# A change to a kernel

A Trainium2 kernel in raw Bass. Each change is traced through the code before it is run; then its result is given, and at the end why.

## The inputs

From the reference program:

~~~python
D_MODEL = 1024
BATCH = 1
SEQ = 512
DEPTH = 1
DEC_BATCH = 8
DEC_SEQ = 4
PAST_LEN = 2048
PAGE_SIZE = 128
D_MIX = D_MODEL
NSA_WIDTH = D_MIX // 2
GM_WIDTH = D_MIX - NSA_WIDTH
HEAD_DIM = 64
N_HEADS = NSA_WIDTH // HEAD_DIM
N_KV = 2
HPG = N_HEADS // N_KV
KV_WIDTH = N_KV * HEAD_DIM
L_BLK = 64
N_SEL = 16
WINDOW = 512
WIN_QBLK = 128
SEL_QBLK = 16
CMP_HIDDEN = 2 * HEAD_DIM
GM_DIM = 64
GM_GROUPS = GM_WIDTH // GM_DIM
CHUNK = 128
N_EGROUPS = 4
EXPERTS_PER_GROUP = 4
N_EXPERTS = N_EGROUPS * EXPERTS_PER_GROUP
TOP_K = 2
EXPERT_HIDDEN = 512
N_PROJ = NSA_WIDTH + 6 * KV_WIDTH + 3 * N_HEADS + 2 * GM_WIDTH
EPS = 1e-6
NEG_INF = -1e30
kernel_name = 'hymba_gmlp_nsa_hmoe_step'
~~~

The reference program's inputs, by name, type and shape:

~~~text
x_prompt: float32 [1, 512, 1024]
x_sample: float32 [8, 4, 1024]
cache_cmp_kv: float32 [1, 160, 128, 2, 2, 64]
cache_sel_kv: float32 [1, 160, 128, 2, 2, 64]
state_win_kv: float32 [1, 8, 512, 2, 2, 64]
page_table: int32 [8, 16]
norm1_g: float32 [1, 1024]
w_in: float32 [1, 1024, 2328]
pe_cmp: float32 [1, 2, 64, 64]
w_cmp1: float32 [1, 2, 4096, 128]
w_cmp2: float32 [1, 2, 128, 64]
gm_ln_g: float32 [1, 8, 64]
gm_ln_b: float32 [1, 8, 64]
w_spatial: float32 [1, 8, 128, 128]
b_spatial: float32 [1, 8, 128]
out_norm_g: float32 [1, 1024]
w_out: float32 [1, 1024, 1024]
norm2_g: float32 [1, 1024]
w_router_group: float32 [1, 1024, 4]
b_router_group: float32 [1, 4]
w_router_expert: float32 [1, 1024, 16]
b_router_expert: float32 [1, 16]
w_gate_e: float32 [1, 16, 1024, 512]
w_up_e: float32 [1, 16, 1024, 512]
w_down_e: float32 [1, 16, 512, 1024]
final_norm_g: float32 [1024]
~~~

## The kernel

This version passes the check below. Parts that the changes do not touch are left out, as marked.

~~~python
from contextlib import ExitStack
import numpy as np
import concourse.bass as bass
from concourse import mybir
F32 = mybir.dt.float32
I32 = mybir.dt.int32
U32 = mybir.dt.uint32
ALU = mybir.AluOpType
ACT = mybir.ActivationFunctionType
AX = mybir.AxisListType.X
P = 128
D = 1024
KD = D // P
SEQ = 512
NB, NT = 8, 4
NS = NB * NT
TOK = SEQ + NS
PT = SEQ // P
TILES = PT + 1
# ... lines 20 to 39 left out
E, EH = 16, 512
FE = EH // P
CAP = 128
MIDDLE_CAP = 96
LIGHT_CAP = 64
TINY_CAP = 32
FIXED = 2
CAPS = (64, 128, 96, 32, 96, 64, 128, 64, 128, 64, 96, 64, 96, 96, 64, 64)
FULL, HEAVY, PLAIN = (sum(c >= least for c in CAPS[FIXED:]) for least in (CAP, MIDDLE_CAP, LIGHT_CAP))
PASSES = 1 + -(-(TOK - TINY_CAP) // CAP)
EPS = 1e-6
def cap_of(n):
    return CAPS[n] if n < E else CAP
# ... lines 53 to 63 left out
C_ID, C_ONE, C_TRI, C_IE = 0, 128, 256, 384
# ... lines 65 to 82 left out
C_ND = C_WB + WIN
# ... lines 84 to 134 left out
    earlier = (i[None, :] < i[:, None]).astype(np.float32).reshape(1, -1)
    return c, alibi, np.repeat(earlier, P, 0)
def hybrid_layer(nc, t, o):
    scratch_h2 = nc.dram_tensor("h2_rows", (TOK, D), F32, kind="Internal").ap()
    scratch_x3 = nc.dram_tensor("x3_rows", (TOK + CAP, D), F32, kind="Internal").ap()
    with ExitStack() as ctx:
# ... lines 141 to 143 left out
        def sem(name):
            if name not in sems:
                sems[name] = ctx.enter_context(nc.semaphore(name))
            return sems[name]
# ... lines 148 to 151 left out
        kwT = sb("kwT", [P, TOK])
# ... lines 153 to 157 left out
        cst = sb("cst", [P, C_ND])
# ... lines 159 to 170 left out
        rt = sb("rt", [P, 512])
        ints = sb("ints", [P, 96], I32)
        slots = qbd[:, :, :].rearrange("p b n -> p (b n)")
        slot_tokens = slots[:, 0:PASSES * E].bitcast(I32)
# ... lines 175 to 180 stand in the diff
        def vcs(b):
            r = 32 + 32 * (b // HALF)
            return kvn[r:r + 32, PT, P * (b % HALF):P * (b % HALF) + P]
        ps = ctx.enter_context(nc.psum_tensor("ps", [P, 8, 512], F32))
        pb = [ps[:, i, :] for i in range(8)]
        ident = cst[:, C_ID:C_ID + P]
        ones = cst[:, C_ONE:C_ONE + P]
        xT = xr[:, 0:KD * TOK].rearrange("p (k n) -> p k n", k=KD)
        sq = [(ugr, vnr)[k // 4][:, (k % 4) * TOK:(k % 4 + 1) * TOK] for k in range(KD)]
# ... lines 190 to 192 left out
        rtok = rt[:, 352:352 + TILES]
        rsq = rt[:, 357:357 + TILES]
# ... lines 195 to 228 left out
        h2 = [tabs[:, 1024 * (1 + k):1024 * (2 + k)] for k in range(2)]
# ... lines 230 to 238 left out
        xe = [ugr[:, 1024 * k:1024 * (k + 1)] for k in range(2)]
        xeT = [vnr[:, 1024 * k:1024 * (k + 1)].rearrange("p (c n) -> p c n", c=KD) for k in range(2)]
# ... lines 241 to 258 left out
        up_spare = (kvf[:, 0:SLOT // 2], cst[:, C_HS:C_HS + SLOT // 2])
# ... lines 260 to 266 left out
        found_rows = work[:, 0:E]
# ... lines 268 to 271 left out
        rank = work[:, 1040:1040 + E - FIXED]
        caps = vcp[:, 0:E]
        excess = work[:, 1072:1072 + E]
        in_place = work[:, 1088:1088 + E - FIXED]
        counts = pb[6][:, E * TILES:E * TILES + E]
        over_shift = work[:, 1104:1264].rearrange("p (i k e) -> p i k e", k=2, i=TILES)
        over_by = work[:, 1264:1274]
        expert_at = ints[:, 32:32 + E - FIXED]
        SPREAD = ((0, 0), (0, 1), (1, 0), (1, 1), (4, 0), (4, 1), (2, 0), (2, 1), (3, 0), (3, 1))
        SUMMED = [[SPREAD.index((i, n)) + 1 for n in range(2)] for i in range(TILES)]
# ... lines 282 to 286 left out
        token_row = work[:, 0:TOK]
        rows_of_last = cst[:, C_SL:C_SL + TOK]
        down_slots = ([ring[:, 0, D * f:D * f + D] for f in range(FE)], [ring[:, 1, D * f:D * f + D] for f in range(FE)],
                      [work[:, D:2 * D], work[:, 2 * D:3 * D], xr[:, SLOT:SLOT + D], cst[:, C_HS:C_HS + D]])
# ... lines 291 to 295 left out
        def y_to(n):
            if n in (E - 2, E - 1):
                at = LIGHT_CAP * (E - 1 - n)
                return y_last[at:at + LIGHT_CAP, :]
            return ye[n % 2][0:cap_of(n), :]
        def same_kind(n):
            return cap_of(n) == cap_of(n - 1) or {cap_of(n), cap_of(n - 1)} == {LIGHT_CAP, TINY_CAP}
        def after(eng, name, value):
            if not isinstance(value, int) or value > 0:
                eng.wait_ge(sem(name), value)
# ... lines 306 to 309 left out
        def expert_units(b, first, eng, last, ahead=None):
# ... lines 311 to 338 left out
        def load_pages(eng, numbers, table, dst, name, part=slice(0, 256)):
            for j, page in enumerate(numbers):
                eng.dma_start(dst[:, 256 * j + part.start:256 * j + part.stop],
                              table[bass.ds(page, 1), :, part].rearrange("o p n -> (o p) n")).then_inc(sem(name), 16)
# ... lines 343 to 360 left out
        ORDER = (0, 1, 2, PT, 3)
        block = ctx.enter_context(nc.Block())
        @block.sync
        def _(sp):
# ... lines 365 to 455 left out
            def gate_in_turn(e, n):
                after(sp, "g_mm", n - 2)
                load(gate_slots[n % 3], slab("w_gate", e), "wg_in%d" % (n % 3))
# ... lines 459 to 461 left out
            def up_in_turn(e, n):
# ... lines 463 to 469 left out
                after(sp, "u_mm", {2: 0, 3: 0, 4: 1}.get(n, n - 2))
# ... lines 471 to 478 left out
            def down(e, n, par, turn):
                after(sp, "y_mm", 2 * n)
                load(ring[:, WD[par], :], slab("w_down", e), "wd_in%d" % par)
            gate_in_turn(0, 0)
# ... lines 483 to 485 left out
            sp.wait_ge(sem("osamp_mm"), 1)
            up_in_turn(1, 1)
# ... lines 488 to 505 stand in the diff
                if n == FIXED + 1:
                    up_in_turn(placed[n], n)
            def down_in_turn(n):
                after(sp, "y_mm", 2 * n - 4)
                if n == E - 1:
                    for f in range(FE):
                        load(down_slots[n % 3][f], slab("w_down", placed[n])[:, D * f:D * f + D], "wd_last%d" % f)
                    return
                if n % 3 < 2:
                    load(ring[:, n % 3, :], slab("w_down", placed[n]), "wd_in%d" % (n % 3))
                    return
                for f in range(FE - 1 if n == FIXED else 0, FE):
                    if n == FIXED:
                        sp.wait_ge(sem("u_mm"), 2)
                    load(down_slots[2][f], slab("w_down", placed[n])[:, D * f:D * f + D], "wd_in2")
            for n in range(FIXED + 1, E):
                if n == E - 1:
                    down_in_turn(n - 1)
                if n == FIXED + 2:
                    up_in_turn(placed[n], n)
# ... lines 526 to 557 left out
        def _(te):
            def mm(out, lhsT, rhs, start=True, stop=True):
                return nc.tensor.matmul(out, lhsT, rhs, start=start, stop=stop)
# ... lines 561 to 569 left out
            def compress(s, between=None):
                last = s == 3
# ... lines 572 to 663 left out
            def importance(hf):
# ... lines 665 to 667 left out
                nc.tensor.transpose(pb[STREAM][0:32, 0:128], small[:, 96:128], ident).then_inc(sem("imp_mm"), 1)
            def window_turned(hf):
# ... lines 670 to 674 left out
                nc.tensor.transpose(pb[SMALL][0:32, 0:128], pwin[:, WIN:WINW], ident).then_inc(sem("win_turned"), 1)
# ... lines 676 to 686 left out
            def selected_turned(hf, m):
# ... lines 688 to 693 left out
                if m == 3:
                    nc.tensor.transpose(pb[SMALL][0:32, 0:128], psel[:, PAST:SELW], ident).then_inc(sem("sel_turned"), 1)
# ... lines 696 to 743 left out
            def compressed_turned(c):
                te.wait_ge(sem("pcp_ready"), c + 1)
                nc.tensor.transpose(pb[7][:, 128:256], xc, ident).then_inc(sem("pct_mm"), 1)
# ... lines 747 to 881 left out
            def out_product(r, n):
# ... lines 883 to 889 left out
                if i == PT:
                    for k in range(KD):
                        for q in range(4):
                            ins = mm(pb[5][NS * q:NS * q + NS, 0:256], mixT[r % 2][:, k, 0:NS],
                                     wo[:, k, 256 * q:256 * q + 256], k == 0, k == KD - 1)
                            if k == KD - 1 and q % 2:
                                ins.then_inc(sem("out_mm"), 1)
# ... lines 897 to 905 left out
                ins.then_inc(sem("out_mm"), 1)
# ... lines 907 to 928 left out
            def rows_in_columns(r, h):
                i = ORDER[r]
# ... lines 931 to 936 left out
                for k in range(4):
                    ins = nc.tensor.transpose(pb[2 + h][:, P * k:P * k + rows],
                                              x2[0:rows, i, W * h + P * k:W * h + P * k + P], ident[0:rows, 0:rows])
                ins.then_inc(sem("x2_turned"), 1)
            def router_parts(r):
                rows = ROWS[ORDER[r]]
# ... lines 943 to 945 left out
                else:
                    te.wait_ge(sem("part_out"), r)
                for m in range(KD // 4):
                    for q in range(4):
                        ins = mm(pb[7][32 * q:32 * q + 32, 0:rows], wrg[:, 4 * m + q, :], h2T[:, 4 * m + q, 0:rows],
                                 m == 0, m == KD // 4 - 1)
# ... lines 952 to 958 stand in the diff
            run = rt[:, 268:284]
            def positions(r):
                after(te, "in_slot", r)
                if r == PT:
                    mm(pb[6][:, E * r:E * r + 2 * E].rearrange("p (k e) -> p k e", e=E), ones,
                       run[:, None, :].to_broadcast([P, 2, E]), True, False)
# ... lines 965 to 981 stand in the diff
                    rows = ROWS[ORDER[r]]
                    for k in range(2):
                        ins = mm(pb[7][0:CAP, 128:128 + E], in_slot[0:rows, r, k, 0:CAP],
                                 slot_of[0:rows, r, k, 1, :], r == 0 and k == 0, r == PT and k == 1)
                ins.then_inc(sem("slot_mm"), 1)
# ... lines 987 to 1006 left out
            for hh in range(H):
                for hf in range(2):
                    at = C_SO + (hf * H + hh) * NS
                    ins = mm(pb[3][0:NS, 64 * hh:64 * hh + 64], cst[:, at:at + NS], osm[:, hf, :], hf == 0, hf == 1)
# ... lines 1011 to 1029 left out
            out_product(3, 0)
            rows_in_columns(2, 0)
            rows_in_columns(2, 1)
# ... lines 1033 to 1043 stand in the diff
                te.wait_ge(sem("xe_in%d" % par), 16 * (turn + 1))
                after(te, "xt_ready", 2 * n)
                for k in range(KD):
                    ins = nc.tensor.transpose(pb[k // 4][:, P * (k % 4):P * (k % 4) + cap],
                                              xe[par][0:cap, P * k:P * k + P], ident[0:cap, 0:cap])
                ins.then_inc(sem("xt_mm"), 1)
# ... lines 1050 to 1056 left out
            def gate_up(e, n, par, turn, light_done=None, cap=CAP, in_turn=False):
                te.wait_ge(sem("xt_ready"), 2 * n + 2)
                if light_done is None:
                    after(te, "h_ready", n)
                else:
                    te.wait_ge(sem("hl_ready"), light_done)
                for bank, done in ((2, "g_mm"), (3, "u_mm")):
# ... lines 1064 to 1095 left out
            def light_gate_up(n):
                te.wait_ge(sem("xt_ready"), 2 * n + 2)
# ... lines 1098 to 1143 left out
            def middle_gate_up(n):
                te.wait_ge(sem("xt_ready"), 2 * n + 2)
# ... lines 1146 to 1188 left out
            def tiny_gate_up(n):
                te.wait_ge(sem("xt_ready"), 2 * n + 2)
# ... lines 1191 to 1207 left out
            def tiny_turned(n):
# ... lines 1209 to 1211 left out
                nc.tensor.transpose(pb[5 + 2 * (n % 2)][:, 0:P], h_tiny, ident).then_inc(sem("hl_turned"), 1)
# ... lines 1213 to 1222 left out
            def turn_of(n):
                rows_turned(n, n, n % 2, n // 2, cap_of(n))
            def first_of(n):
# ... lines 1226 to 1231 left out
                else:
                    gate_up(n, n, n % 2, n // 2, split_before(n) if n and is_split(n - 1) else None, cap_of(n), True)
            def last_of(n):
# ... lines 1235 to 1237 left out
                    light_down(n)
                elif is_split(n):
# ... lines 1240 to 1246 stand in the diff
            light_turned(0)
            first_of(1)
            turn_of(2)
            last_of(0)
            te.wait_ge(sem("flag_ready"), 1)
            for n in range(2, E - 1):
                first_of(n)
                turn_of(n + 1)
# ... lines 1255 to 1264 left out
            more = te.value_load(ints[0:1, 80:81], min_val=0, max_val=1)
# ... lines 1266 to 1302 left out
        def _(act):
# ... lines 1304 to 1374 left out
            def importance(hf):
                act.wait_ge(sem("imp_mm"), hf + 1)
                nc.scalar.copy(ptc[hf], pb[STREAM][0:32, 0:128]).then_inc(sem("ptc_out"), 1)
# ... lines 1378 to 1385 left out
            def window_turned(hf):
                act.wait_ge(sem("win_turned"), hf + 1)
                nc.scalar.copy(pwin[:, 0:WIN], pb[STREAM][:, :])
                nc.scalar.copy(ptcw, pb[SMALL][0:32, 0:128]).then_inc(sem("ptw_out"), 1)
# ... lines 1390 to 1393 left out
            def selected_turned(hf, m):
                act.wait_ge(sem("sel_turned"), 5 * hf + m + 1)
                nc.scalar.copy(psel[:, 512 * m:512 * m + 512], pb[STREAM][:, :]).then_inc(sem("pts_out"), 1)
                if m == 3:
                    act.wait_ge(sem("sel_turned"), 5 * hf + 5)
                    nc.scalar.copy(ptcs, pb[SMALL][0:32, 0:128]).then_inc(sem("pts_out"), 1)
# ... lines 1400 to 1415 left out
            def compressed_out(c):
                act.wait_ge(sem("pcv_mm"), c + 1)
                for k in range(2):
                    nc.scalar.copy(ov[:, 2 * c + k, :], pb[7 - k][:, :]).then_inc(sem("pcv_ready"), 1)
            def exponentials(s):
# ... lines 1421 to 1426 left out
                for h in hs:
                    for g in range(G):
# ... lines 1429 to 1431 left out
                        A(v, v, ACT.Exp, scale=-1.0, bias=rt[:, 160 + u % 32:161 + u % 32],
                          accum_out=rt[:, total:total + 1]).then_inc(sem("probs"), 1)
                        u += 1
            def probs_out(s):
# ... lines 1436 to 1440 left out
                nc.scalar.copy(pts[s % 2][:, 0, 0:n], pb[4][:, 0:n]).then_inc(sem("pt_out0"), 1)
            def results_out(pair, s):
                act.wait_ge(sem("pv_mm"), s + 1)
                after(act, "o_turned", pair - 1)
                nc.scalar.copy(oT[pair % 2], pb[6][:, :]).then_inc(sem("oT_ready"), 1)
# ... lines 1446 to 1450 left out
            nc.scalar.copy(peb[:, :], pb[7][:, 500:502]).then_inc(sem("peb_ready"), 1)
# ... lines 1452 to 1488 left out
            def gated_square(i):
                after(act, "mix_sq", i)
                A(vcp[0:ROWS[i], :], ug[0:ROWS[i], i, :], ACT.Square,
                  accum_out=rt[0:ROWS[i], 362 + i:363 + i]).then_inc(sem("mix_sq"), 1)
            def mix_square(i, junk):
                act.wait_ge(sem("mix_sq"), TILES + ORDER.index(i))
                A(junk, ov[0:ROWS[i], i, :], ACT.Square, accum_out=rt[0:ROWS[i], 367 + i:368 + i]).then_inc(sem("mix_sq"), 1)
# ... lines 1496 to 1498 left out
            def mixed(r):
                rows = ROWS[ORDER[r]]
                act.wait_ge(sem("mix_used"), r + 1)
                if r >= 2:
                    act.wait_ge(sem("out_mm"), 2 * (r - 1))
# ... lines 1504 to 1516 left out
            def normed(r):
# ... lines 1518 to 1520 left out
                act.wait_ge(sem("h2_ready"), 2 * r + 1)
                A(h2[r % 2][0:rows, :], h2[r % 2][0:rows, :], ACT.Copy, scale=small[0:rows, 48 + i:49 + i]
                  ).then_inc(sem("h2_ready"), 1)
# ... lines 1524 to 1553 left out
            nc.scalar.copy(ov[0:NS, PT, :], pb[3][0:NS, :]).then_inc(sem("osamp_out"), 1)
# ... lines 1555 to 1580 left out
            A(rt[:, 284:304], rt[:, 284:304], ACT.Exp).then_inc(sem("rt_exp"), 1)
            A(rt[:, 304:309], rt[:, 304:309], ACT.Exp).then_inc(sem("rt_exp"), 1)
            def rows_out(n):
                par = n % 2
# ... lines 1585 to 1590 stand in the diff
                par = n % 2
                act.wait_ge(sem("g_mm"), n + 1)
                after(act, "h_ready", n - 1)
                cap = cap_of(n)
                if cap == TINY_CAP:
                    A(sg_tiny, pb[2][:, 0:128], ACT.Silu).then_inc(sem("silu"), 1)
                    return
                if cap == LIGHT_CAP:
                    A(sg_light, pb[2][:, 0:256], ACT.Silu).then_inc(sem("silu"), 1)
                    return
                if cap == MIDDLE_CAP:
                    A(sg_middle, pb[2][:, 0:384], ACT.Silu).then_inc(sem("silu"), 1)
                    return
                A(sg[par][:, :, 0:cap], pb[2][:, :].rearrange("p (f n) -> p f n", f=FE)[:, :, 0:cap], ACT.Silu).then_inc(sem("silu"), 1)
            def y_out(n):
                act.wait_ge(sem("y_mm"), 2 * n + 1)
                if n not in (E - 2, E - 1):
                    after(act, "y_added", 16 * adds_to(n - 1))
                cap = cap_of(n)
                par = n % 2
                if cap == TINY_CAP:
# ... lines 1612 to 1624 left out
                A(y_to(n)[:, 0:512], pb[4 + 2 * par][0:cap, :], ACT.Copy, scale=slot_w[0:cap, n:n + 1]).then_inc(sem("y_out0"), 1)
# ... lines 1626 to 1666 left out
        def _(dve):
            V = nc.vector
            chain = [0]
            def link(ins):
                chain[0] += 1
                ins.then_inc(sem("dve_step"), 1)
                dve.wait_ge(sem("dve_step"), chain[0])
# ... lines 1674 to 1796 left out
            def small_scores(hf):
# ... lines 1798 to 1804 left out
                ttr(pc, out[:, 0:32], cst[:, C_SB:C_SB + BLKS], mc).then_inc(sem("cmp_biased"), 1)
# ... lines 1806 to 1817 left out
            def importance(hf):
# ... lines 1819 to 1827 left out
                if hf == 1:
                    V.tensor_tensor(penalty, penalty, cst[:, C_BL:C_BL + BLKS], ALU.add).then_inc(sem("penalty_ready"), 1)
# ... lines 1830 to 1868 left out
            def bias(s):
# ... lines 1870 to 1877 left out
                for h in hs:
                    for g in range(G):
                        at = (h - hs[0]) * n
                        ttr(prob[s % 3][:, g, at:at + n], pb[g][:, at:at + n], distance[:, SEQ - n:SEQ],
                            rt[:, 160 + u % 32:161 + u % 32], 2.0 ** -(HPG * g + h)).then_inc(sem("biased"), 1)
# ... lines 1883 to 1994 left out
            empty_row = rt[:, 505:506]
# ... lines 1996 to 1998 left out
            oh = rt[:, 188:268].rearrange("p (i e) -> p i e", e=E)
            run = rt[:, 268:284]
# ... lines 2001 to 2007 left out
            nowhere = work[0:CAP, 2544:2544 + E]
# ... lines 2009 to 2026 left out
            def residual(r, n):
# ... lines 2028 to 2032 left out
                dve.wait_ge(sem("out_mm"), 2 * r + n + 1)
# ... lines 2034 to 2054 left out
            def parts_out(r):
                rows = ROWS[ORDER[r]]
                dve.wait_ge(sem("logit_mm"), 2 * r + 1)
                V.tensor_copy(part_logits[r % 2][:, 0:rows], pb[7][:, 0:rows]).then_inc(sem("part_out"), 1)
            def chosen_of(r):
# ... lines 2060 to 2063 left out
                dve.wait_ge(sem("logit_mm"), 2 * r + 2)
# ... lines 2065 to 2070 left out
                link(V.tensor_tensor(le.rearrange("p (g e) -> p g e", g=4), lg[:, 8:24].rearrange("p (g e) -> p g e", g=4),
                                     mask4[:, :, None].to_broadcast([P, 4, 4]), ALU.add))
# ... lines 2073 to 2077 left out
                if rows < P:
                    link(V.memset(oh[:, r, :], 0.0))
                V.tensor_scalar(oh[0:rows, r, :], turned16[0:rows, :], 0.5 * BIG, None, ALU.is_gt
# ... lines 2081 to 2084 left out
                link(V.tensor_tensor(chosen[:, r, 1, :], oh[:, r, :], chosen[:, r, 0, :], ALU.subtract))
                V.tensor_scalar(slot_of[:, r, :, 0, :], chosen[:, r, :, :], token[:, i:i + 1], None, ALU.mult)
                link(V.tensor_scalar(ge[:, r, :], lg[:, 0:4], gmax[:, 0:1], None, ALU.subtract))
            def placed(r):
                dve.wait_ge(sem("pos_mm"), r + 1)
                link(V.tensor_tensor(prod, chosen[:, r, :, :],
                                     pb[6][:, None, E * r:E * r + E].to_broadcast([P, 2, E]), ALU.mult))
                if r == 0:
                    link(V.tensor_copy(run, oh[:, 0, :]))
                elif r < PT:
                    link(V.tensor_tensor(run, run, oh[:, r, :], ALU.add))
                link(V.tensor_reduce(pos[:, r, :], prod, AX, ALU.add))
                slots_of(r)
            def slots_of(r):
                rows = ROWS[ORDER[r]]
# ... lines 2100 to 2105 stand in the diff
            norm_of(0)
            residual(1, 0)
            columns_out(0)
# ... lines 2109 to 2114 left out
            placed(0)
# ... lines 2116 to 2122 left out
            placed(1)
# ... lines 2124 to 2127 left out
            columns_out(3)
            placed(2)
            parts_out(3)
# ... lines 2131 to 2141 stand in the diff
                V.tensor_scalar(nowhere[:, 0:cols], found, 0.0, empty_row[0:CAP, :], ALU.is_equal, ALU.mult
                                ).then_inc(sem("nowhere"), 1)
                dve.wait_ge(sem("nowhere"), step)
# ... lines 2145 to 2161 stand in the diff
                                     count_key[:, :, None].to_broadcast([P, n, n]), ALU.is_gt))
                link(V.tensor_reduce(rank, heavier, AX, ALU.add))
            def experts_ranked():
                n = E - FIXED
                link(V.tensor_tensor(placing, rank[:, None, :].to_broadcast([P, n, n]),
                                     cst[:, C_SX:C_SX + n][:, :, None].to_broadcast([P, n, n]), ALU.is_equal))
                link(V.tensor_tensor(picked, placing,
                                     cst[:, C_IE + FIXED:C_IE + E][:, None, :].to_broadcast([P, n, n]), ALU.mult))
                link(V.tensor_reduce(in_place, picked, AX, ALU.add))
                V.tensor_copy(expert_at, in_place).then_inc(sem("experts_placed"), 1)
            def in_order(table):
                n = E - FIXED
                link(V.tensor_tensor(picked, placing, table[:, None, FIXED:E].to_broadcast([P, n, n]), ALU.mult))
                link(V.tensor_reduce(in_place, picked, AX, ALU.add))
            def placed_tables():
                in_order(found_rows)
                link(V.tensor_scalar(nowhere[:, 0:E - FIXED], in_place, 0.0, empty_row, ALU.is_equal, ALU.mult))
# ... lines 2179 to 2185 stand in the diff
                for q in range(4):
                    V.tensor_copy(slot_w_rest[32 * q:32 * q + 32, :], slot_w[64:96, 0:E])
                    V.tensor_copy(slot_w_low[32 * q:32 * q + 32, :], slot_w[0:32, 0:E])
                V.tensor_copy(slot_w_high[64:128, :], slot_w[0:64, 0:E]).then_inc(sem("slots_ready"), 1)
            def overflow_flag():
                top = rt[:, 511:512]
                for n in range(FIXED):
                    link(V.memset(caps[:, n:n + 1], float(CAPS[n])))
                link(V.tensor_scalar(caps[:, FIXED:E], rank, PLAIN - 0.5, float(LIGHT_CAP - TINY_CAP), ALU.is_lt, ALU.mult))
                for kinds, more_places in ((HEAVY, MIDDLE_CAP - LIGHT_CAP), (FULL, CAP - MIDDLE_CAP)):
                    link(V.tensor_scalar(count_key, rank, kinds - 0.5, float(more_places), ALU.is_lt, ALU.mult))
                    link(V.tensor_tensor(caps[:, FIXED:E], caps[:, FIXED:E], count_key, ALU.add))
                link(V.tensor_scalar(caps[:, FIXED:E], caps[:, FIXED:E], float(TINY_CAP), None, ALU.add))
                link(V.tensor_tensor(excess, counts, caps, ALU.subtract))
                link(V.tensor_reduce(top, excess, AX, ALU.max))
# ... lines 2201 to 2209 stand in the diff
            link(V.tensor_scalar(w1c, ex2, 1.0, None, ALU.add))
            link(V.reciprocal(w1c, w1c))
            link(V.tensor_tensor(wk[:, :, 0], w1c, gsum, ALU.mult))
# ... lines 2213 to 2225 stand in the diff
                dve.wait_ge(sem("silu"), n + 1)
                cap = cap_of(n)
                if cap < CAP:
                    after(dve, "hl_turned", split_before(n if same_kind(n) else n - 1))
                    if cap == TINY_CAP:
                        ins = V.tensor_tensor(h_tiny, sg_tiny, pb[3][:, 0:128], ALU.mult)
                    elif cap == LIGHT_CAP:
# ... lines 2233 to 2237 left out
                after(dve, "y_mm", 2 if n == 1 else 2 * n - 2)
                V.tensor_tensor(he[par][:, :, 0:cap], sg[par][:, :, 0:cap], pb[3][:, :].rearrange("p (f n) -> p f n", f=FE)[:, :, 0:cap], ALU.mult
# ... lines 2240 to 2250 left out
            def y_out(n):
# ... lines 2252 to 2254 left out
                cap = cap_of(n)
# ... lines 2256 to 2262 left out
                if cap == MIDDLE_CAP:
# ... lines 2264 to 2270 left out
                if cap == LIGHT_CAP:
                    V.tensor_scalar(y_to(n)[:, 512:1024], pb[4 + 2 * par][64:64 + LIGHT_CAP, :],
                                    slot_w_high[64:64 + LIGHT_CAP, n:n + 1], None, ALU.mult).then_inc(sem("y_out1"), 1)
                    return
                V.tensor_scalar(y_to(n)[:, 512:1024], pb[5 + 2 * par][0:cap, :], slot_w[0:cap, n:n + 1], None, ALU.mult
                                ).then_inc(sem("y_out1"), 1)
            def last_expert_rows():
# ... lines 2278 to 2280 left out
                V.tensor_copy(last_slot[0:LIGHT_CAP, :], slot_tokens[0:LIGHT_CAP, E - 1:E])
                link(V.tensor_copy(last_slot[LIGHT_CAP:2 * LIGHT_CAP, :], slot_tokens[0:LIGHT_CAP, E - 2:E - 1]))
                V.tensor_scalar(rows_of_last, token_row, last_slot, None, ALU.is_equal
# ... lines 2284 to 2290 stand in the diff
                for n in range(E * b, E * b + E - 1):
                    rows_out(n + 1)
# ... lines 2293 to 2307 left out
            more = dve.value_load(ints[0:1, 80:81], min_val=0, max_val=1)
# ... lines 2309 to 2359 left out
            with dve.Else():
# ... lines 2361 to 2365 left out
                for b in range(1, PASSES):
# ... lines 2367 to 2370 left out
                    ins.then_inc(sem("nowhere"), 1)
                    dve.wait_ge(sem("nowhere"), 2 * b)
# ... lines 2373 to 2382 left out
        def _(po):
            def store(dst, src, name, n=16):
                po.dma_start(dst, src).then_inc(sem(name), 16)
            nc.gpsimd.iota(ints[:, 20:25], pattern=[[P, TILES]], base=0, channel_multiplier=1).then_inc(sem("iota"), 1)
# ... lines 2387 to 2423 left out
            nc.gpsimd.tensor_tensor(psel[:, 0:PAST].rearrange("p (b l) -> p b l", b=BLKS),
                                    penalty[:, :, None].to_broadcast([P, BLKS, L]),
                                    cst[:, C_OF:C_OF + L][:, None, :].to_broadcast([P, BLKS, L]), ALU.add
                                    ).then_inc(sem("penalty_spread"), 1)
            po.wait_ge(sem("attn_done"), 1)
            nc.gpsimd.iota(slot_row_i, pattern=[[1, CAP]], base=1, channel_multiplier=0).then_inc(sem("iota"), 1)
            nc.gpsimd.iota(token_row_i, pattern=[[1, TOK]], base=0, channel_multiplier=0).then_inc(sem("iota"), 1)
            def raw_rows_stored(r):
                i = ORDER[r]
                rows = ROWS[i]
                po.wait_ge(sem("x2_ready"), 2 * r + 2)
                po.dma_start(scratch_x3[i * P:i * P + rows, :], x2[0:rows, i, :]).then_inc(sem("x2_out"), 16)
            def times_vector(r):
                i = ORDER[r]
# ... lines 2438 to 2443 stand in the diff
                ins.then_inc(sem("h2_ready"), 1)
            def rows_stored(r):
                i = ORDER[r]
                rows = ROWS[i]
# ... lines 2448 to 2453 stand in the diff
                raw_rows_stored(r)
                rows_stored(r)
            po.wait_ge(sem("mix_used"), TILES)
            for k in range(2):
                nc.gpsimd.memset(xe[k], 0.0).then_inc(sem("iota"), 1)
            po.wait_ge(sem("iota"), 5)
            po.dma_start(scratch_x3[TOK:TOK + CAP, :], xe[0][0:CAP, :]).then_inc(sem("x2_out"), 16)
            times_vector(PT)
            rows_stored(PT)
            raw_rows_stored(PT)
# ... lines 2464 to 2470 stand in the diff
                    po.wait_ge(sem("slots_ready"), 2)
                cap = cap_of(n)
                po.indirect_dma_start(xe[n % 2][0:cap, :], None, scratch_h2,
                                      bass.IndirectOffsetOnAxis(slot_tokens[0:cap, n:n + 1].bitcast(U32), 0),
                                      bounds_check=last_token, oob_is_err=False).then_inc(sem("xe_in%d" % (n % 2)), 16)
            def added(n):
                po.wait_ge(sem("y_out0"), n + 1)
                po.wait_ge(sem("y_out1"), n + 1)
                if n == 0:
                    po.wait_ge(sem("x2_out"), 16 * (TILES + 1))
                after(po, "y_added", 16 * adds_to(n))
                cap = cap_of(n)
# ... lines 2483 to 2489 stand in the diff
                    gathered(n)
                    added(n - 3)
# ... lines 2492 to 2497 left out
            more = po.value_load(ints[0:1, 80:81], min_val=0, max_val=1)
# ... lines 2499 to 2515 left out
    consts, alibi, earlier = constants()
# ... lines 2517 to 2563 left out
~~~

## The check

Each version is built for the chip and then run in the instruction-level simulator with its race detector on. The run must end, and the outputs must be finite and agree with the reference within bounds. A version can fail by a data race, a semaphore race, a deadlock, NaN or inf, wrong values, a read of memory that it has not written, or a refusal by the build. The simulator fills memory that was never written with NaN and refuses most reads of bytes that still belong to an earlier tile.

## Change 1, to the kernel above

~~~diff
--- before.py
+++ after.py
@@ -175,6 +175,8 @@
         slot_w = slots[:, PASSES * E:2 * PASSES * E]
         slot_row = kcs[:, 0:CAP]
         slot_row_i = kcs[:, P:P + CAP].bitcast(I32)
+        first_here = rt[:, 372:372 + LIGHT_CAP]
+        first_found = ints[:, 28:29]
         in_slot = qT[:, :, :].rearrange("p i n -> p (i n)")[:, 0:2 * TILES * P].rearrange("p (i k n) -> p i k n", i=TILES, k=2)
         slot_of = ksT[:, 0:320].rearrange("p (i k v e) -> p i k v e", k=2, i=TILES, v=2)
         chosen = ksT[:, 320:480].rearrange("p (i k e) -> p i k e", k=2, i=TILES)
@@ -488,18 +490,18 @@
             sp.wait_ge(sem("mix_used"), ORDER.index(PT) + 1)
             for n in range(2):
                 load(gf[n], t["gf"][:, W * n:W * n + W].to_broadcast([P, W]), "vectors_in")
-            sp.wait_ge(sem("out_mm"), 2 * TILES)
+            sp.wait_ge(sem("logit_mm"), 2 * PT)
             gate_in_turn(1, 1)
             sp.wait_ge(sem("x2_out"), 16 * (TILES + 1))
             sp.wait_ge(sem("experts_placed"), 1)
             def expert_of(n):
                 return sp.value_load(expert_at[0:1, n - FIXED:n - FIXED + 1], min_val=0, max_val=E - 1)
             placed = {FIXED: expert_of(FIXED)}
-            sp.wait_ge(sem("xe_in0"), 16)
-            gate_in_turn(placed[2], 2)
             sp.wait_ge(sem("logit_mm"), 2 * TILES - 1)
             for k in range(2):
                 sp.wait_ge(sem("h2_out%d" % k), 16 * (3 - k))
+            gate_in_turn(placed[2], 2)
+            sp.wait_ge(sem("xt_mm"), 1)
             up_in_turn(placed[2], 2)
             for n in range(FIXED + 1, E):
                 placed[n] = expert_of(n)
@@ -952,7 +954,7 @@
                 ins.then_inc(sem("logit_mm"), 1)
             def router_sum(r):
                 rows = ROWS[ORDER[r]]
-                te.wait_ge(sem("part_out"), r + 1)
+                te.wait_ge(sem("part_out"), r + 1 if r < PT else r + 2)
                 after(te, "logit_out", r)
                 mm(pb[7][0:rows, 256:280], part_logits[r % 2][:, 0:rows], quarter_sum).then_inc(sem("logit_mm"), 1)
             oh = rt[:, 188:268].rearrange("p (i e) -> p i e", e=E)
@@ -965,17 +967,16 @@
                 elif r:
                     mm(pb[6][:, E * r:E * r + E], ones, run, True, False)
                 te.wait_ge(sem("onehot_ready"), r + 1)
-                ins = mm(pb[6][:, E * r:E * r + E], cst[:, C_TRI:C_TRI + P], oh[:, r, :], r == 0, r < PT)
+                mm(pb[6][:, E * r:E * r + E], cst[:, C_TRI:C_TRI + P], oh[:, r, :], r == 0, r < PT).then_inc(sem("pos_mm"), 1)
                 if r == PT:
-                    ins = mm(pb[6][:, E * TILES:E * TILES + E], ones, oh[:, r, :], False, True)
-                ins.then_inc(sem("pos_mm"), 1)
+                    mm(pb[6][:, E * TILES:E * TILES + E], ones, oh[:, r, :], False, True).then_inc(sem("pos_mm"), 1)
             def tokens_in_slots(r, first=0):
-                te.wait_ge(sem("in_slot"), first + r + 1)
+                te.wait_ge(sem("in_slot"), first + r + (2 if first or r == PT else 1))
                 rows = ROWS[ORDER[r]]
                 for k in range(2):
                     ins = mm(pb[1][0:CAP, 0:E], in_slot[0:rows, r, k, 0:CAP],
-                             slot_of[0:rows, r, k, 0, :], r == 0 and k == 0, r == PT and k == 1)
-                if r == PT:
+                             slot_of[0:rows, r, k, 0, :], r == 0 and k == 0, r >= PT - 1 and k == 1)
+                if r == PT or r == PT - 1 and not first:
                     ins.then_inc(sem("slot_mm"), 1)
             def weights_in_slots():
                 for r in range(TILES):
@@ -1033,11 +1034,24 @@
             positions(1)
             out_product(4, 0)
             out_product(4, 1)
+            tokens_in_slots(3)
             rows_in_columns(4, 1)
             router_parts(4)
-            tokens_in_slots(3)
             router_sum(4)
+            def first_rows_gathered():
+                te.wait_ge(sem("xe_in0"), 16)
+                for k in range(KD):
+                    mm(pb[0][:, LIGHT_CAP * k:LIGHT_CAP * (k + 1)], xe[0][0:LIGHT_CAP, P * k:P * k + P],
+                       ident[0:LIGHT_CAP, 0:LIGHT_CAP], k == 0, False)
+            def first_rows_here():
+                te.wait_ge(sem("h2_ready"), 2 * TILES)
+                te.wait_ge(sem("in_slot"), TILES)
+                for k in range(KD):
+                    ins = mm(pb[0][:, LIGHT_CAP * k:LIGHT_CAP * (k + 1)], h2[0][:, P * k:P * k + P], first_here, False, k == KD - 1)
+                ins.then_inc(sem("xt_mm"), 1)
             positions(4)
+            first_rows_gathered()
+            first_rows_here()
             tokens_in_slots(4)
             te.wait_ge(sem("weights_ready"), 2)
             def rows_turned(e, n, par, turn, cap=CAP):
@@ -1240,7 +1254,6 @@
                     middle_down(n)
                 else:
                     down(n, n, n % 2, n // 2, cap_of(n), True)
-            turn_of(0)
             first_of(0)
             turn_of(1)
             weights_in_slots()
@@ -1585,6 +1598,10 @@
                 act.wait_ge(sem("xt_mm"), n + 1)
                 after(act, "u_mm", n - 1)
                 cap = cap_of(n)
+                if n == 0:
+                    nc.scalar.copy(xeT[0][:, 0:4, 0:cap], pb[0][:, 0:4 * cap].rearrange("p (k n) -> p k n", k=4)
+                                   ).then_inc(sem("xt_ready"), 1)
+                    return
                 nc.scalar.copy(xeT[par][:, 0:4, 0:cap], pb[0][:, :].rearrange("p (k n) -> p k n", k=4)[:, :, 0:cap]
                                ).then_inc(sem("xt_ready"), 1)
             def silu(n):
@@ -2100,6 +2117,16 @@
                 V.tensor_tensor(in_slot[0:rows, r, :, 0:CAP], slot_row[0:rows, None, :].to_broadcast([rows, 2, CAP]),
                                 pos[0:rows, r, :, None].to_broadcast([rows, 2, CAP]), ALU.is_equal
                                 ).then_inc(sem("in_slot"), 1)
+            def first_earlier():
+                dve.wait_ge(sem("slot_mm"), 1)
+                link(V.tensor_scalar(nowhere[:, 0:1], pb[1][0:CAP, 0:1], 0.0, empty_row[0:CAP, :], ALU.is_equal, ALU.mult))
+                V.scalar_tensor_tensor(out=first_found, in0=nowhere[:, 0:1], scalar=-1.0, in1=pb[1][0:CAP, 0:1],
+                                       op0=ALU.add, op1=ALU.add).then_inc(sem("part_out"), 1)
+            def first_last():
+                dve.wait_ge(sem("pos_mm"), TILES)
+                V.scalar_tensor_tensor(out=first_here, in0=slot_row[:, 0:LIGHT_CAP], scalar=pb[6][:, E * PT:E * PT + 1],
+                                       in1=oh[:, PT, 0:1].to_broadcast([P, LIGHT_CAP]), op0=ALU.is_equal, op1=ALU.mult
+                                       ).then_inc(sem("in_slot"), 1)
             residual(0, 0)
             residual(0, 1)
             routing_prepared()
@@ -2131,11 +2158,13 @@
             chosen_of(3)
             placed(3)
             residual(4, 1)
+            first_earlier()
             columns_out(4)
             norm_of(4)
             parts_out(4)
             chosen_of(4)
             dve.sem_inc(sem("weights_ready"), 1)
+            first_last()
             placed(4)
             def tokens_from(found, dst, step):
                 cap, cols = found.shape
@@ -2145,17 +2174,18 @@
                 V.scalar_tensor_tensor(out=dst, in0=nowhere[:, 0:cols], scalar=-1.0, in1=found,
                                        op0=ALU.add, op1=ALU.add).then_inc(sem("slots_ready"), 1)
             def token_table(b):
-                dve.wait_ge(sem("slot_mm"), 2 * b + 1)
+                dve.wait_ge(sem("slot_mm"), 2 * b + 2)
                 tokens_from(pb[1][0:CAP, 0:E], slot_tokens[0:CAP, E * b:E * b + E], 2 * b + 1)
             def weight_table(b):
-                dve.wait_ge(sem("slot_mm"), 2 * b + 2)
+                dve.wait_ge(sem("slot_mm"), 2 * b + 3)
                 V.tensor_copy(slot_w[0:CAP, E * b:E * b + E], pb[7][0:CAP, 128:128 + E]).then_inc(sem("slots_ready"), 1)
             def fixed_tokens():
-                dve.wait_ge(sem("slot_mm"), 1)
+                dve.wait_ge(sem("slot_mm"), 2)
                 tokens_from(pb[1][0:CAP, 0:FIXED], slot_tokens[0:CAP, 0:FIXED], 1)
                 link(V.tensor_copy(found_rows, pb[1][:, 0:E]))
             def experts_weighed():
                 n = E - FIXED
+                dve.wait_ge(sem("pos_mm"), TILES + 1)
                 link(V.scalar_tensor_tensor(out=count_key, in0=cst[:, C_IE + FIXED:C_IE + E], scalar=-1.0 / 32,
                                             in1=counts[:, FIXED:E], op0=ALU.mult, op1=ALU.add))
                 link(V.tensor_tensor(heavier, count_key[:, None, :].to_broadcast([P, n, n]),
@@ -2179,7 +2209,7 @@
                 V.scalar_tensor_tensor(out=slot_tokens[:, FIXED:E], in0=nowhere[:, 0:E - FIXED], scalar=-1.0, in1=in_place,
                                        op0=ALU.add, op1=ALU.add).then_inc(sem("slots_ready"), 1)
             def placed_weights():
-                dve.wait_ge(sem("slot_mm"), 2)
+                dve.wait_ge(sem("slot_mm"), 3)
                 in_order(pb[7][:, 128:128 + E])
                 link(V.tensor_copy(slot_w[:, 0:FIXED], pb[7][:, 128:128 + FIXED]))
                 link(V.tensor_copy(slot_w[:, FIXED:E], in_place))
@@ -2201,9 +2231,21 @@
                 link(V.tensor_scalar(top, top, 0.5, None, ALU.is_gt))
                 V.tensor_copy(ints[:, 80:81], top).then_inc(sem("flag_ready"), 1)
                 dve.wait_ge(sem("flag_ready"), 1)
+            def rows_out(n):
+                par = n % 2
+                dve.wait_ge(sem("xt_mm"), n + 1)
+                after(dve, "u_mm", n - 1)
+                cap = cap_of(n)
+                if n == 0:
+                    V.tensor_copy(xeT[0][:, 4:8, 0:cap], pb[0][:, 4 * cap:8 * cap].rearrange("p (k n) -> p k n", k=4)
+                                  ).then_inc(sem("xt_ready"), 1)
+                    return
+                V.tensor_copy(xeT[par][:, 4:8, 0:cap], pb[1][:, :].rearrange("p (k n) -> p k n", k=4)[:, :, 0:cap]
+                              ).then_inc(sem("xt_ready"), 1)
             experts_weighed()
+            rows_out(0)
+            experts_ranked()
             fixed_tokens()
-            experts_ranked()
             dve.wait_ge(sem("rt_exp"), 2)
             link(V.tensor_reduce(gsum, ge, AX, ALU.add))
             link(V.reciprocal(gsum, gsum))
@@ -2213,13 +2255,6 @@
             link(V.tensor_tensor(wk[:, :, 1], wk[:, :, 0], ex2, ALU.mult))
             V.tensor_tensor(slot_of[:, :, :, 1, :], chosen, wk[:, :, :, None].to_broadcast([P, TILES, 2, E]), ALU.mult
                             ).then_inc(sem("weights_ready"), 1)
-            def rows_out(n):
-                par = n % 2
-                dve.wait_ge(sem("xt_mm"), n + 1)
-                after(dve, "u_mm", n - 1)
-                cap = cap_of(n)
-                V.tensor_copy(xeT[par][:, 4:8, 0:cap], pb[1][:, :].rearrange("p (k n) -> p k n", k=4)[:, :, 0:cap]
-                              ).then_inc(sem("xt_ready"), 1)
             def multiplied(n):
                 par = n % 2
                 dve.wait_ge(sem("u_mm"), n + 1)
@@ -2284,7 +2319,8 @@
                                 ).then_inc(sem("last_rows"), 1)
                 dve.wait_ge(sem("last_rows"), 2)
             def experts(b):
-                rows_out(E * b)
+                if b:
+                    rows_out(E * b)
                 if b == 0:
                     placed_tables()
                     overflow_flag()
@@ -2438,6 +2474,8 @@
                 rows = ROWS[i]
                 after(po, "h2_out%d" % (r % 2), 16 * (r // 2))
                 for n in range(2):
+                    if r == PT and n == 1:
+                        first_gathered()
                     po.wait_ge(sem("x2_ready"), 2 * r + n + 1)
                     ins = nc.gpsimd.tensor_tensor(h2[r % 2][0:rows, W * n:W * n + W], x2[0:rows, i, W * n:W * n + W],
                                                   g2[0:rows, W * n:W * n + W], ALU.mult)
@@ -2448,6 +2486,15 @@
                 po.wait_ge(sem("h2_ready"), 2 * r + 2)
                 po.dma_start(scratch_h2[i * P:i * P + rows, :], h2[r % 2][0:rows, :]
                              ).then_inc(sem("h2_out%d" % (r % 2)), 16)
+            last_token = po.to_reg(TOK - 1)
+            def first_gathered():
+                po.wait_ge(sem("part_out"), PT + 1)
+                po.wait_ge(sem("x2_out"), 16 * TILES)
+                for k in range(2):
+                    po.wait_ge(sem("h2_out%d" % k), 32)
+                po.indirect_dma_start(xe[0][0:LIGHT_CAP, :], None, scratch_h2,
+                                      bass.IndirectOffsetOnAxis(first_found[0:LIGHT_CAP, :].bitcast(U32), 0),
+                                      bounds_check=last_token, oob_is_err=False).then_inc(sem("xe_in0"), 16)
             po.wait_ge(sem("vectors_in"), 48)
             for r in range(PT):
                 times_vector(r)
@@ -2464,7 +2511,6 @@
             for k in range(2):
                 po.wait_ge(sem("h2_out%d" % k), 16 * (3 - k))
             po.wait_ge(sem("slots_ready"), 1)
-            last_token = po.to_reg(TOK - 1)
             def gathered(n):
                 after(po, "xt_mm", n - 1)
                 if n == FIXED:
@@ -2483,7 +2529,8 @@
                 po.indirect_dma_start(scratch_x3, bass.IndirectOffsetOnAxis(slot_tokens[0:cap, n:n + 1].bitcast(U32), 0),
                                       ye[n % 2][0:cap, :], None, compute_op=ALU.add, bounds_check=last_token, oob_is_err=False).then_inc(sem("y_added"), 16)
             def experts(b):
-                gathered(E * b)
+                if b:
+                    gathered(E * b)
                 gathered(E * b + 1)
                 gathered(E * b + 2)
                 for n in range(E * b + 3, E * b + E):
~~~

### Trace

1. The hunks, in order.
- Two new views: `first_here = rt[:, 372:436]` and `first_found = ints[:, 28:29]`.
- SP: `gate_in_turn(1, 1)` now waits on `logit_mm` 8; gate 2 moves behind the `h2_out` waits; up 2 waits on `xt_mm` 1.
- TE `router_sum`: round 4 waits on `part_out` 6.
- TE `positions`: round 4 increments `pos_mm` twice.
- TE `tokens_in_slots`: new `in_slot` values, one extra `slot_mm` at r = 3.
- TE order: `tokens_in_slots(3)` moves earlier; two new matmul groups write `pb[0]`; `turn_of(0)` is removed.
- ACT `rows_out(0)` reads `pb[0][:, 0:256]`.
- DVE: `first_earlier` and `first_last` are new; the `slot_mm` waits rise by one; `experts_weighed` waits on `pos_mm` 6.
- DVE `rows_out` moves up; for n = 0 it reads `pb[0][:, 256:512]`.
- Pool: `first_gathered` gathers into `xe[0][0:64]`; `last_token` moves up; `gathered(0)` is dropped.

2. Is `part_out` still unambiguous? All increments come from the DVE: `parts_out(0..3)` give 1 to 4, `first_earlier` gives 5, `parts_out(4)` gives 6. `router_parts(4)` waits for 4, `first_gathered` for `PT + 1` = 5, `router_sum(4)` for 6. Each value names one writer.

3. `pos_mm`, `in_slot` and `slot_mm`.
- `pos_mm`: rounds 0 to 3 give 1 to 4; round 4 gives 5 for the positions and 6 for the counts. `first_last` and `placed(4)` wait for 5; `experts_weighed` waits for 6.
- `in_slot`: `placed(0..3)` give 1 to 4, `first_last` gives 5, `placed(4)` gives 6. `first_rows_here` waits for 5 and `tokens_in_slots(4)` for 0 + 4 + 2 = 6. `positions(4)` waits for 4.
- `slot_mm`: r = 3 gives 1, r = 4 gives 2, `weights_in_slots` gives 3. `first_earlier` waits for 1, `fixed_tokens` for 2, `placed_weights` for 3, `token_table(1)` for 4.

The counts agree.

4. Cycles of waits. `first_gathered` needs `x2_out` 16·5 = 80: four `raw_rows_stored` and the zero store, all issued earlier on Pool, with `raw_rows_stored(PT)` issued only afterwards. It needs `h2_out0` and `h2_out1` at 32: rounds 0 and 2, rounds 1 and 3. `first_earlier` needs `tokens_in_slots(3)`, which needs `placed(3)`, earlier on the DVE. `times_vector(4)` blocks on `part_out` 5 before its second half, and `first_earlier` stands before `norm_of(4)`, so `h2_ready` can still reach 10. The printed waits form no cycle.

5. Who writes `xe[0]` before it is read? The memset zeroes it, Pool waits on `iota` 5, and the zero store reads it. `x2_out` 80 holds the gather until that read has landed. TE reads it after `xe_in0` 16. Skipped indices leave zeros, which add nothing. `rows_turned(2)` waits for 16·2 = 32, the gather of expert 2, as before.

6. The accumulation in `pb[0]`. Only k = 0 of `first_rows_gathered` starts a group. It clears the bits of the bank on all four quadrants, since `xe[0][0:64, 128k:128k+128]` gives 128 output partitions. k = 1 to 7 overwrite columns 64 to 511. `first_rows_here` then adds `h2[0]ᵀ · first_here` on set bits. ORDER[4] = 3 is a 128-row tile held in `h2[4 % 2]`. The arithmetic holds.

7. `pb[1]` around `first_earlier`. It reads `pb[1][0:128, 0:1]` after `slot_mm` 1. `tokens_in_slots(4)` writes that bank after `in_slot` 6, which follows on the DVE. `rows_in_columns` writes banks 2 and 3. Each new DVE instruction has one PSUM tensor input. This one closes on `in_slot` 6.

8. `pb[6]` around `first_last`. The increment to 5 now sits on the `C_TRI` matmul, and the counts matmul into columns 80 to 95 of the same bank follows at once. `first_last` reads column 64 as a pointer scalar and `placed(4)` reads columns 64 to 79, both after `pos_mm` 5 only. Before the change the single increment sat on the last matmul. A TE write and a DVE read of bank 6, all quadrants, are now unordered. The columns are disjoint, but the Trainium skill, "PSUM — Partial Sum Buffer", states that two engines on one bank and quadrant collide whether or not they touch the same bytes. This is a bank conflict.

9. The two readers of `pb[0]`. `first_rows_here` ends with `then_inc(sem("xt_mm"), 1)`, value 1.
- ACT: `act.wait_ge(sem("xt_mm"), n + 1)`, then `after(act, "u_mm", -1)`, which emits nothing, then the copy from `pb[0][:, 0:4 * cap]`, columns 0 to 255.
- DVE: the same two waits, then the copy from `pb[0][:, 4 * cap:8 * cap]`, columns 256 to 511.

Both span partitions 0 to 127 of bank 0. For n ≥ 1 ACT reads `pb[0]` and the DVE reads `pb[1]`, so the passing code kept the two engines on separate banks. Does anything order them for n = 0? Before its copy the DVE runs `placed(4)` and `experts_weighed`, which wait on `pos_mm` and `dve_step`, both independent of ACT's copy. The wait on `rt_exp` 2 comes after the copy, and those exponentials precede ACT's `rows_out` definition. ACT's calling lines are left out, but its function holds no wait on `xt_ready`. The same skill page counts a ScalarE read against a VectorE read as a collision, at disjoint columns too. Both are released by one increment, so this is a second unordered pair.

10. Remaining places.
- `turn_of(0)` took away its `xe_in0` wait, now in `first_rows_gathered`, and its `xt_mm` increment, now in `first_rows_here`. `turn_of(1)` rewrites banks 0 and 1 after `xt_ready` 2, which covers both copies. `fixed_tokens` now follows DVE `rows_out(0)` and reads `pb[1]`; `turn_of(1)` also waits on `xe_in1`, whose gather waits on `slots_ready` 1 from `tokens_from`. The trailing `found_rows` copy comes after that increment, as it did before, but formerly `xt_ready` 2 followed it and now precedes it. `turn_of(1)` writes `pb[1]` with no printed wait on that copy: a third candidate race.
- `gathered(2)` waits on `xt_mm` 1, after TE has read `xe[0]`.
- `first_here` starts at 372, just past the `367 + i` columns; other users of 372 to 435 are left out.
- What `gate_slots` and the up slots alias is left out, so the SP moves cannot be judged.

11. Weighing. The semaphore counts agree, no cycle appears, and the new operands are legal. Three pairs lack an order. First met is bank 6: the counts matmul against `first_last` and `placed(4)`. Next is bank 0, read by ACT and DVE on the same `xt_mm` value. Last is the `found_rows` read of `pb[1][:, 0:16]` against the transposes of `turn_of(1)`, which overlap in bytes, a read against a write. The missing orders do not depend on the schedule. The forecast is a data race on PSUM.

Verdict before the run: it fails with a data race (chance of passing: 14 in 100).

### Result

The version failed with a data race.

~~~text
PsumBankConflict: PSUM bank conflict (core 0): DVE READ(ps) and the earlier PE WRITE(ps) both use PSUM bank 6, partitions 0-31, and nothing orders them: the earlier instruction is PE instruction #1635 and engine DVE is only synchronized with PE instructions through #1634.
Prior Instruction I-4597 :  PE Matmult out=[dt.float32@ps_set+3152:[[4096, 128], [1, 16]]] in=[dt.float32@rt_set+252:[[512, 128], [1, 16]], dt.float32@cst_set+128:[[2576, 128], [1, 128]]] start_tensor_calc=False stop_tensor_calc=True tile_size=(128, 128) tile_position=(0, 0)  update:S[pos_mm]++1
Current Instruction I-9458 : DVE TensorScalarPtr wait:S[pos_mm]>=5 out=[dt.float32@rt_set+372:[[512, 128], [1, 64]]] in=[dt.float32@kcs_set:[[256, 128], [1, 64]], dt.float32@ps_set+3136:[[4096, 128], [1, 1]], dt.float32@rt_set+252:[[512, 128], [0, 64]]] op0=AluOpType.is_equal reverse0=False op1=AluOpType.mult reverse1=False apply_transpose=False is_tensor_scalar_addr=False is_scalar_tensor_tensor=True is_tensor_tensor_scan=False negate_second_output=False  update:S[in_slot]++1
~~~

## Trying a fix

Step 8 found this fault: PE #1635 is the counts matmul, `ps` 3152 being bank 6 column 80, while `first_last` waits on `pos_mm` 5, reached by #1634, the `C_TRI` matmul. One round-4 increment on the counts matmul orders `first_last` and `placed(4)` alike. The same slip in step 9, bank 0, needs a wait too.

~~~diff
--- before.py
+++ after.py
@@ -968,7 +968,8 @@
                     mm(pb[6][:, E * r:E * r + E], ones, run, True, False)
                 te.wait_ge(sem("onehot_ready"), r + 1)
-                mm(pb[6][:, E * r:E * r + E], cst[:, C_TRI:C_TRI + P], oh[:, r, :], r == 0, r < PT).then_inc(sem("pos_mm"), 1)
+                ins = mm(pb[6][:, E * r:E * r + E], cst[:, C_TRI:C_TRI + P], oh[:, r, :], r == 0, r < PT)
                 if r == PT:
-                    mm(pb[6][:, E * TILES:E * TILES + E], ones, oh[:, r, :], False, True).then_inc(sem("pos_mm"), 1)
+                    ins = mm(pb[6][:, E * TILES:E * TILES + E], ones, oh[:, r, :], False, True)
+                ins.then_inc(sem("pos_mm"), 1)
             def tokens_in_slots(r, first=0):
                 te.wait_ge(sem("in_slot"), first + r + (2 if first or r == PT else 1))
@@ -1600,4 +1601,5 @@
                 cap = cap_of(n)
                 if n == 0:
+                    act.wait_ge(sem("xt_ready"), 1)
                     nc.scalar.copy(xeT[0][:, 0:4, 0:cap], pb[0][:, 0:4 * cap].rearrange("p (k n) -> p k n", k=4)
                                    ).then_inc(sem("xt_ready"), 1)
@@ -2186,5 +2188,4 @@
             def experts_weighed():
                 n = E - FIXED
-                dve.wait_ge(sem("pos_mm"), TILES + 1)
                 link(V.scalar_tensor_tensor(out=count_key, in0=cst[:, C_IE + FIXED:C_IE + E], scalar=-1.0 / 32,
                                             in1=counts[:, FIXED:E], op0=ALU.mult, op1=ALU.add))
~~~

`pos_mm` ends at 5, after both matmuls, so the wait for 6 goes. ACT now copies from bank 0 only after the DVE's copy has raised `xt_ready` to 1; the DVE reaches that copy without needing ACT's, so no cycle appears. The `found_rows` copy precedes the DVE's printed increment behind `weights_ready` 2, which TE awaits before `turn_of(1)`. The remaining risk is in left-out aliases of `rt` columns 372 to 435 and the SP slots. Passing is likelier than not. Chance of passing: 76 in 100.

The patched version stopped with an error in the simulator.

~~~text
RuntimeError: I-4618: start=False matmul into ps outside an open accumulation group in that PSUM bank (none started, already stopped, or the data belongs to another group): missing start=True?
~~~

### A second try, on top of the first

The first fault is gone, and another that it hid now shows. The message names a `start=False` matmul in a closed group. Counting TE instructions from the counts matmul I-4597: one wait, eight matmuls, two waits, eight matmuls and one wait make I-4618 likely the first matmul of `tokens_in_slots(4)`. The change set `r >= PT - 1 and k == 1`, so round 3 stops the `pb[1]` group for `first_earlier`, and round 4 adds to it without a start. The overflow passes have the same slip. A bare start would drop rounds 0 to 3. The early sum can stay closed if round 4 opens a fresh group over all five rounds, whose `in_slot` operands must persist anyway for `weights_in_slots`. Overflow passes should stop only at round 4. This closes each sum before its reader.

~~~diff
--- before.py
+++ after.py
@@ -974,8 +974,10 @@
             def tokens_in_slots(r, first=0):
                 te.wait_ge(sem("in_slot"), first + r + (2 if first or r == PT else 1))
-                rows = ROWS[ORDER[r]]
-                for k in range(2):
-                    ins = mm(pb[1][0:CAP, 0:E], in_slot[0:rows, r, k, 0:CAP],
-                             slot_of[0:rows, r, k, 0, :], r == 0 and k == 0, r >= PT - 1 and k == 1)
+                closes = r == PT or r == PT - 1 and not first
+                for m in (range(TILES) if r == PT and not first else (r,)):
+                    rows = ROWS[ORDER[m]]
+                    for k in range(2):
+                        ins = mm(pb[1][0:CAP, 0:E], in_slot[0:rows, m, k, 0:CAP],
+                                 slot_of[0:rows, m, k, 0, :], m == 0 and k == 0, closes and m == r and k == 1)
                 if r == PT or r == PT - 1 and not first:
                     ins.then_inc(sem("slot_mm"), 1)
~~~

Round 4 now starts its own group after `in_slot` 6, which follows the DVE's read in `first_earlier`, and stops once at the last matmul, which raises `slot_mm` to 2. No count changes. The DVE writes `in_slot` and the token half of `slot_of` before it raises `in_slot` to 6, which round 4 awaits, and rewrites neither before waiting for `slot_mm` 2, so the repeated reads are ordered. The run ended just past the new `pb[0]` matmuls, so their readers and the SP loads of gate 2 and up 2 remain untested. Chance of passing: 76 in 100.

The patched version passed the check.

The check passed with the edits of both tries in place; the patched version was not run on a chip. The `xt_ready` wait on bank 0 was not tested alone. The first try calls the bank 0 pair the same slip, but it is a different one: two engines read one bank on the same `xt_mm` value, and no increment moved to an earlier matmul of a sequence. The patch cures the bank 6 conflict. It gives up the early `pos_mm` release before the counts matmul and the overlap of the two bank 0 copies, and round 4 repeats eight matmuls. The early gather of expert 0's rows stays.

## Why change 1 failed

The rule comes from the Trainium skill, "PSUM — Partial Sum Buffer": two engines on one bank and quadrant collide even at disjoint columns. In the kernel before the change, the single increment sat on the counts matmul, the last write, so `placed(4)` waited for it.

A chip would be harmed whenever the two accesses overlap in time, with status 1004 and possibly wrong reads; that is not run.

The second fault follows another rule: the simulator refuses a `start=False` matmul, as this kernel issues it, once a stop has closed the group in its bank and quadrants. Before the change only `r == PT and k == 1` stopped the `pb[1]` group. On trn2 the same page says that the last-matmul flag has no observable effect and that the bits stay set, so by that page a chip would have gone on adding. The second try therefore meets the simulator's rule on groups; it removes no fault that this page gives for a chip.

The trace in hindsight. Step 8 decided it, naming the pair that the message reports.

The second fault went unseen. Step 1 leaves out the new stop flag `r >= PT - 1 and k == 1`, and step 7 checks only the order of accesses to `pb[1]`, not whether its group is open.

Step 7 is false in "Each new DVE instruction has one PSUM tensor input": `first_last` has none, only a PSUM pointer scalar.

Step 9's fault was not run alone; the patched version orders that pair. Step 10 is false in "no printed wait on that copy", and step 11 counts one unordered pair too many. TE passes `te.wait_ge(sem("weights_ready"), 2)` before `turn_of(1)`, and the second printed increment of `weights_ready` sits on the DVE's `slot_of` write, after the linked `found_rows` copy.

Step 5 takes for granted that the index of an empty slot is skipped, which rests on the value of `empty_row`, left out. Step 2's wait for `router_parts(4)` and step 9's ACT call order also rested on left-out lines.

To carry over. When a semaphore increment moves from the last matmul of a sequence to an earlier one, list the matmuls still issued after it and check that no ScalarE or VectorE access released by that value, and not ordered against them in another way, touches their PSUM bank and quadrant, pointer scalars and disjoint columns included. When a stop flag moves earlier, check that no later matmul adds to the closed group without a new start, since the simulator refuses it.
